# A change to a kernel

A Trainium2 kernel in raw Bass. Each change is traced through the code before it is run; then its result is given, and at the end why.

## The inputs

From the reference program:

~~~python
D_MODEL = 1024
BATCH = 1
SEQ = 512
DEPTH = 1
DA_HEADS = 8
DA_HEAD_DIM = 64
DA_V_DIM = 2 * DA_HEAD_DIM
DA_QK = DA_HEADS * 2 * DA_HEAD_DIM
DA_WIDTH = DA_HEADS * DA_V_DIM
DN_HEADS = 8
DN_KEY_DIM = 128
DN_VAL_DIM = 128
DN_QK = DN_HEADS * DN_KEY_DIM
DN_WIDTH = DN_HEADS * DN_VAL_DIM
DN_CONV = 4
DN_CHUNK = 64
MEM_LEN = 256
CA_HEADS = 4
CA_HEAD_DIM = 256
CA_WIDTH = CA_HEADS * CA_HEAD_DIM
N_BRANCH = 3
BRANCH_WIDTH = 1024
D_FF = 4 * D_MODEL
REL_BUCKETS = 32
REL_MAX_EXACT = 16
REL_MAX_DIST = 128
Q_BLOCK = 128
EPS = 1e-6
IN_SPLITS = (DA_QK, DA_QK, DA_WIDTH,
             DN_QK, DN_QK, DN_WIDTH, DN_WIDTH,
             DN_HEADS, DN_HEADS,
             CA_WIDTH,
             N_BRANCH * D_MODEL)
IN_WIDTH = sum(IN_SPLITS)
SPLIT_IDX = tuple(int(i) for i in np.cumsum(IN_SPLITS)[:-1])
kernel_name = "hybrid_diffattn_gdn_memxattn_gated_merge"
_drawn_inputs = setup_inputs
def setup_inputs(seed: int = 0) -> dict:
    key = jax.random.key(seed)
    ks = jax.random.split(key, 24)
    nrm = jax.random.normal
    f32 = jnp.float32
    return {
        "x": nrm(ks[0], (BATCH, SEQ, D_MODEL), f32),
        "mem": nrm(ks[1], (BATCH, MEM_LEN, D_MODEL), f32),
        "rel_bias": 0.5 * nrm(ks[2], (REL_BUCKETS, DA_HEADS), f32),
        "w_in": nrm(ks[3], (DEPTH, D_MODEL, IN_WIDTH), f32) * D_MODEL ** -0.5,
        "conv_w": nrm(ks[4], (DEPTH, DN_CONV, 2 * DN_QK + DN_WIDTH), f32) * DN_CONV ** -0.5,
        "dn_a_log": jnp.log(jax.random.uniform(ks[5], (DEPTH, DN_HEADS), f32, 1.0, 16.0)),
        "dn_dt_bias": 0.1 * nrm(ks[6], (DEPTH, DN_HEADS), f32),
        "dn_norm_g": 1.0 + 0.1 * nrm(ks[7], (DEPTH, DN_VAL_DIM), f32),
        "da_lambda": 0.1 * nrm(ks[8], (DEPTH, 4, DA_HEAD_DIM), f32),
        "da_subln_g": 1.0 + 0.1 * nrm(ks[9], (DEPTH, DA_V_DIM), f32),
        "mem_norm_g": 1.0 + 0.1 * nrm(ks[10], (DEPTH, D_MODEL), f32),
        "w_mem_kv": nrm(ks[11], (DEPTH, D_MODEL, 2 * CA_WIDTH), f32) * D_MODEL ** -0.5,
        "w_branch": nrm(ks[12], (DEPTH, N_BRANCH, BRANCH_WIDTH, D_MODEL), f32) * BRANCH_WIDTH ** -0.5,
        "w_out": nrm(ks[13], (DEPTH, D_MODEL, D_MODEL), f32) * D_MODEL ** -0.5,
        "ln_mix_pre": 1.0 + 0.1 * nrm(ks[14], (DEPTH, D_MODEL), f32),
        "ln_mix_post": 1.0 + 0.1 * nrm(ks[15], (DEPTH, D_MODEL), f32),
        "ln_ff_pre": 1.0 + 0.1 * nrm(ks[16], (DEPTH, D_MODEL), f32),
        "ln_ff_post": 1.0 + 0.1 * nrm(ks[17], (DEPTH, D_MODEL), f32),
        "w_ff1": nrm(ks[18], (DEPTH, D_MODEL, D_FF), f32) * D_MODEL ** -0.5,
        "w_ff2": nrm(ks[19], (DEPTH, D_FF, D_MODEL), f32) * D_FF ** -0.5,
    }
def setup_inputs(seed=0):
    import zlib
    import numpy as np
    out = dict(_drawn_inputs(seed))
    spreads = {}
    factors = {'dn_dt_bias': 36.675,
     'mem_norm_g': 4.746,
     'dn_a_log': 3.177,
     'dn_norm_g': 4.55,
     'da_subln_g': 2.768}
    for name, (base, spread) in spreads.items():
        noise = np.random.default_rng([zlib.crc32(name.encode()), seed]).standard_normal(out[name].shape)
        drawn = base * np.exp(spread * noise) if base else spread * noise
        out[name] = __import__('jax').numpy.asarray(drawn.astype(out[name].dtype))
    for name, factor in factors.items():
        out[name] = (out[name] * factor).astype(out[name].dtype)
    return out
~~~

## The kernel

This version passes the check below. Parts that the changes do not touch are left out, as marked.

~~~python
import math
from contextlib import ExitStack
import numpy as np
import concourse.bass as bass
from concourse import mybir
F32 = mybir.dt.float32
F32R = mybir.dt.float32r
I32 = mybir.dt.int32
ALU = mybir.AluOpType
ACT = mybir.ActivationFunctionType
AX_X = mybir.AxisListType.X
P = 128
D = 1024
S = 512
KT = D // P
ST = S // P
MEM = 256
MT = MEM // P
DFF = 4 * D
HA, DA = 8, 64
HB = 8
HC = 4
EPS = 1e-6
LAM_INIT = 0.8 - 0.6 * math.exp(-0.3 * 0)
BUCKETS, MAX_EXACT, MAX_DIST = 32, 16, 128
SPAN = 3 * P
NEG = -1e30
NM = 7
COL = {"aq": 0, "ak": D, "av": 2 * D, "dq": 3 * D, "dk": 4 * D, "dv": 5 * D, "dz": 6 * D,
       "ba": 7 * D, "cq": 7 * D + 2 * HB, "gate": 8 * D + 2 * HB}
RAW, SPL, WIDE = 3, 3, 5
C_ID, C_UPTO, C_AFTER, C_MASK0, C_CAUS = 0, 1, 2, 3, 3 + NM
NCONST = 4 + NM
PC_PRE, PC_MEM, PC_FF = 0, 8, 16
PC_SUB, PC_DNG = 24, 25
PC_CONV = 26
PC_ALOG = PC_CONV + 96
PC_DTB = PC_ALOG + HB
PC_LAM = PC_DTB + HB
PC_POST = PC_LAM + 4 * DA
NPAR = PC_POST + 2 * KT
PARTS = {"mv": "A", "cs": "AD", "ct": "A", "cv": "A", "av": "A", "as0": "A", "as1": "AD", "at": "A",
# ... lines 43 to 46 left out
PE_US = {"dE": 1.79, "dL": 1.79, "dA": 1.79, "dU": 1.79, "dW": 1.79, "T1": 0.55, "Za": 0.55, "Wb": 1.05, "Z5": 0.55, "W5": 0.9, "Zl": 1.2, "Wl": 1.2, "sa": 0.45,
         "sb": 1.35, "cs": 3.44, "cv": 3.43, "as0": 1.3, "as1": 1.35, "at": 1.09, "ap": 2.24, "av": 0.44, "ay": 0.44}
ACT_US = {"dL": 1.6, "Wb": 0.45, "Z5": 0.45, "W5": 2.1, "Zl": 0.62, "sb": 0.45, "cs": 2.9, "as0": 2.3, "as1": 2.9, "at": 1.5, "ap": 0.65,
          "av": 0.65, "ay": 0.75}
DVE_US = {"dv": 1.3, "dk": 7.8, "dq": 6.5, "dqT": 1.3, "dL": 2.9, "dA": 1.9, "T1": 0.5, "Za": 0.5, "Wb": 0.6, "W5": 0.5, "Wl": 0.8, "sa": 0.5, "sb": 0.8,
          "sb_last": 7.2, "dO": 1.4}
POOL_US = {"dk": 2.0, "dkT": 2.0, "dkb": 2.0, "dL": 2.5, "dA": 4.5}
MAX_US = {"cs": 1.7, "as0": 3.2, "as1": 3.6}
SCALE_US = {"cs": 1.7, "as1": 5.8, "ap": 6.0}
HOP, MARGIN = 0.2, 0.5
ISSUE_US = {"T1": 2.4, "Za": 2.4, "Wb": 4.6, "Z5": 1.2, "W5": 1.7}
ORDER = [("conv", 0), ("z", 0), ("gate", 1), ("mem", 0), ("cq", 0), ("gate", 1), ("cq", 1), ("conv", 1),
# ... lines 59 to 61 left out
def attn_steps():
    out = [("mv", 0), ("mv", 1)]
    for h in range(HC):
        out += [("cs", h), ("ct", h), ("cv", h)]
    for h in range(HA):
        out += [("av", h), ("as0", h), ("as1", h), ("at", h), ("ap", h), ("ay", h)]
    return out
# ... lines 69 to 81 left out
def vector_before(step):
    kind, p, c = step
    return {"dq": ("dv", p, 0), "dE": ("dv", p, 0), "dkT": ("dk", p, 0), "dkb": ("dk", p, 0), "dL": ("dk", p, 0),
            "T1": ("dL", p, 0), "dqT": ("dL", p, 0), "dA": ("dL", p, 0), "dqd": ("dqT", p, 0)}.get(kind)
def scalar_before(step):
    kind, p, c = step
    if kind == "Za":
        return ("dkb", p, 0) if c == 1 else ("dqd", p, 0) if c == 2 else ("Wb", p, c - 2)
    return {"T1": ("dkb", p, 0), "Z5": ("Wb", p, 3), "Zl": ("Z5", p, 5)}.get(kind)
def pool_before(step):
    kind, p, c = step
    return {("dE", 0): ("dk", p, 0), ("dW", 0): ("dkb", p, 0), ("sb", 0): ("dA", p, 0),
            ("Za", 1): ("dL", p, 0), ("dU", 0): ("dA", p, 0)}.get((kind, c))
# ... lines 95 to 104 left out
                      "cq": [("cq", 2 * n + i) for i in range(2)],
                      "head": [(k, n) for k in ("aq", "ak", "av")]}[kind]
    need_free = {}
    for p in range(1, HB // 2):
        for i in range(2):
            for k in ("dv", "dk", "dq"):
                need_free[(k, 2 * p + i)] = (k, p - 1, 0)
            need_free[("dz", 2 * p + i)] = ("dO", p - 1, 0)
    for j in range(2 * HC):
        need_free[("cq", j)] = ("mv", 1) if j < 4 else ("cs", j // 2 - 2)
    for h in range(HA):
        for k in ("aq", "ak", "av"):
            need_free[(k, h)] = ("cv", HC - 1) if h < 2 else ("as1" if k != "av" else "av", h - 2)
    return tiles, need_free
FIRST = 6
PE_AT = {3: (("rows", ST),), 4: (("rows", ST + 1), ("ba_rows",)), 5: (("ba",),), 6: (("bias",),), 11: (("decay",),)}
ACT_AT = {4: (("ba",),), 5: (("beta",),), 6: (("bias",),), 11: (("decay",),)}
DVE_AT = {5: (("beta_in",),), 7: (("beta",),)}
SP_AT = {9: (("bias", 0),)}
def first_order():
    order = {e: [] for e in ("PE", "ACT", "DVE", "POOL", "SP")}
    for n in range(2 * FIRST):
        t = n // 2
        for e, at in (("PE", PE_AT), ("ACT", ACT_AT), ("DVE", DVE_AT), ("SP", SP_AT)):
            order[e] += at.get(n, ())
        order["PE"].append(("main", t, KT // 2 * (n % 2), KT // 2 * (n % 2 + 1)))
        if n % 2 and t < FIRST - 1:
            order["ACT"] += [("evac", t), ("hi", t + SPL)]
            order["DVE"] += [("lo", t + SPL), ("conv", t)]
            order["SP"].append(("load", t + RAW))
        elif n % 2 == 0 and t:
            order["ACT"].append(("fin", t - 1))
            order["DVE"].append(("fin", t - 1))
    return order
# ... lines 139 to 151 left out
    last = {t: ("PE", "main", t) + parts[t][-1] for t in range(n_mix)}
    busy, needs, queue = {}, {}, {}
    def add(engine, family, item, us, deps):
        key = (engine,) + item
        busy[key], needs[key] = us, [d for d in deps if d is not None]
        queue.setdefault(engine, {}).setdefault(family, []).append(key)
# ... lines 158 to 203 left out
        after = scalar_before(s)
        j = i if after is None else d_idx[after] + 1
        deps = [("ACT", "delta", j) for j in range(j) if "A" in PARTS[delta[j][0]]][-1:]
        after = vector_before(s)
# ... lines 208 to 216 left out
        mm = ("PE", "delta", i)
# ... lines 218 to 314 left out
    for half in range(2):
# ... lines 316 to 318 left out
def counts(steps, part):
    out = [0]
    for s in steps:
        out.append(out[-1] + (part in PARTS[s[0]]))
    return out
def kinds_before(steps, names):
    out = [0]
    for s in steps:
        out.append(out[-1] + (s[0] in names))
    return out
def view(ap, dims, offset=0):
    return bass.AP(tensor=ap.tensor, offset=ap.offset + offset, ap=[list(ap.ap[0])] + [list(d) for d in dims])
def along(ap, n):
    return view(ap, [list(ap.ap[1]), [0, n]])
def over(ap, m):
    return view(ap, [[0, m], list(ap.ap[1])])
def flat(ap3):
    return ap3.rearrange("p a b -> p (a b)")
def build(nc, weights, x, mem, w_ba, params, consts, onehot, relb, post_g, y_dram, gate_dram, f_dram, frep_dram, out):
    TILES, N_MIX, ORDER_OF, NEED_FREE = plan_tiles()
    NT = len(TILES)
    ATTN, DELTA = attn_steps(), delta_steps()
# ... lines 341 to 352 left out
    SC_A = DA ** -0.5
    SC_C = (D // HC) ** -0.5
    with ExitStack() as ctx:
        def sem(name):
            return ctx.enter_context(nc.semaphore(name))
        def sb_in(c):
            return lambda name, shape, dt=F32: c.enter_context(nc.sbuf_tensor(name, shape, dt))
        sb = sb_in(ctx)
        acc = ctx.enter_context(nc.psum_tensor("acc", [P, 2, 512], F32))
        ps_a = ctx.enter_context(nc.psum_tensor("ps_a", [P, 3, 512], F32))
        ps_d = ctx.enter_context(nc.psum_tensor("ps_d", [P, 3, 512], F32))
# ... lines 364 to 375 left out
        n_hi = sm("n_hi", [P, KT, S], F32R)
        n_lo = sm("n_lo", [P, KT, S], F32R)
        strip = sm("strip", [P, HA, 2 * P])
        beta = sm("beta", [P, HB, ST])
# ... lines 380 to 399 left out
        ba = sf("ba", [P, 6, HB, ST])
# ... lines 401 to 404 left out
        B = {n: sd_("d_" + n, [P, 8, P]) for n in names}
        Q, SCR, K, KB, V, QT, QDT, KTT, KBT, ET, LT, AT, TT = (B[n] for n in names)
        TF, U, WT, O = QT, Q, SCR, LT
        HP = (slice(0, P // 2), slice(P // 2, P))
        QB = P // 4
        BLK = [slice(q * QB, (q + 1) * QB) for q in range(4)]
        def part_of(buf, n, width=QB):
            return flat(buf[:])[:, n * 256:n * 256 + 8 * width].rearrange("p (a b) -> p a b", b=width)
        X0, LD = part_of(KBT, 0), part_of(KBT, 1)
        XS = flat(SCR[:]).rearrange("p (l a b) -> p l a b", l=4, b=QB)
        TP, TN, TR = (part_of(TT, n) for n in range(3))
# ... lines 416 to 480 left out
        rows = sb_in(part)("rows", [P, 2, D])
# ... lines 482 to 486 left out
        n2_hi = sl("n2_hi", [P, KT, S], F32R)
        n2_lo = sl("n2_lo", [P, KT, S], F32R)
# ... lines 489 to 496 left out
        hi_ready = sem("hi_ready")
        lo_ready = sem("lo_ready")
        tile_used = sem("tile_used")
# ... lines 500 to 512 left out
        su_lo2 = sem("su_lo2")
        su_tr = sem("su_tr")
        su_full = sem("su_full")
        su_hi = sem("su_hi")
        su_lo = sem("su_lo")
        ba_split = sem("ba_split")
        ba_rows = sem("ba_rows")
# ... lines 520 to 575 left out
        n2h = sem("n2h")
        n2l = sem("n2l")
# ... lines 578 to 585 left out
        LAMS, LAME, NLAM = smd[:, 2:4], smd[:, 4:6], smd[:, 6:7]
# ... lines 587 to 591 left out
        BR = (2, 0, 1)
        N_BR = 3 * KT
        GSUB, GDN = smd[:, 7:8], smd[:, 8:9]
# ... lines 595 to 599 left out
        N_SU = ST + MT
        POOL_ROWS = (0, 2, 4, 5)
# ... lines 602 to 605 left out
        def t_bank(kt, q):
            return {0: q * P, 1: 512 + q * P, 2: 1024 + q * P, 3: 512}[kt]
        def t_pack(kt, q):
            return t_bank(kt, q) if kt != 2 else 1024 + (q - 2) * P
        LATE = []
# ... lines 611 to 615 left out
        L_F1 = [32, 56]
        L_F2 = [48, 72]
        T_OUT = LATE[N_BR][1]
        T_WIDE = T_OUT + SPL
# ... lines 620 to 623 left out
        def hi_of_tile(t):
            return w_hi[:, slot[t]] if slot[t] < SPL else wx_hi[:, slot[t] - SPL]
        def lo_of_tile(t):
            return w_lo[:, slot[t]] if slot[t] < SPL else wx_lo[:, slot[t] - SPL]
        def split_after(r):
            t0, k = LATE[r][1:]
            n = SPL if r < N_BR else WIDE
            a = t0 + n if r != N_BR else T_WIDE
            return range(a, min(t0 + k + n, NT))
        def tiles_of(n):
            return LATE[n][1] if n < len(LATE) else NT
        EXP_KINDS = ("cs", "as0", "as1")
        def small_out(bank, rows=slice(0, P)):
            return ps_d[rows, bank, 0:256].rearrange("p (a b) -> p a b", b=QB)
        def mid_out(bank, rows):
            return ps_d[rows, bank].rearrange("p (a b) -> p a b", b=P // 2)
        def row_parts(j):
            if j < ST:
                return n_hi[:, :, j * P:(j + 1) * P], n_lo[:, :, j * P:(j + 1) * P]
            return m_hi[:, :, (j - ST) * P:(j - ST + 1) * P], m_lo[:, :, (j - ST) * P:(j - ST + 1) * P]
        H, HF = 5, 4
        HALF = (slice(0, S // 2), slice(S // 2, S))
        OUT_PARTS = ([(m, slice(0, S)) for m in range(KT - H)] + [(m, HALF[0]) for m in range(KT - H, KT)]
                     + [(m, HALF[1]) for m in range(KT - H, KT)])
        sums_before = [sum(0 < m < KT - 1 for m, _ in OUT_PARTS[:e]) for e in range(len(OUT_PARTS) + 1)]
        SUMS = (0, sums_before[-1])
        def result_bank(r):
            if r == N_BR + KT - 1:
                return ps_a[:, 2]
            if L_F1[0] <= r < L_F1[0] + HF:
                return (ps_d[:, 2], ps_a[:, 2], acc[:, 0], acc[:, 1])[r - L_F1[0]]
            return acc[:, r % 2]
        trio = [ps_a, ps_d, acc]
        from_f, back = (lambda i: trio[i % 3]), (lambda i: trio[(0, 1, 1, 0)[i]])
        def two(ps):
            return flat(ps[:])[:, 0:1024]
        def blocks(ap):
            return ap.rearrange("p (a b) -> p a b", b=P)
        @block.sync
        def _(sp):
# ... lines 664 to 668 left out
            def load(t):
                if t < NT:
                    if t >= RAW:
                        sp.wait_ge(lo_ready, t - RAW + 1)
                    sp.dma_start(w_raw[:, t % RAW], weights[t]).then_inc(ld[t % RAW], 16)
            load(0)
# ... lines 675 to 680 left out
            sp.dma_start(relb_sb, relb).then_inc(in_relb, 16)
            def bias(step):
                if step == 0:
                    sp.wait_ge(f_sb, 1)
                    sp.dma_start(f_dram, f_row).then_inc(f_out, 16)
                elif step == 1:
                    sp.wait_ge(f_out, 16)
                    sp.dma_start(frep_dram, bass.AP(tensor=f_dram.tensor, offset=f_dram.offset,
                                                    ap=[[SPAN, HA], [0, P], [1, SPAN]])).then_inc(f_rep, 16)
                elif step == 2:
                    sp.wait_ge(f_rep, 16)
                    sp.dma_start(strip[:], bass.AP(tensor=frep_dram.tensor, offset=frep_dram.offset + P - 1,
                                                   ap=[[SPAN - 1, P], [P * SPAN, HA], [1, 2 * P]])).then_inc(strip_in, 16)
            def load_gate(r):
                if r >= 2:
                    sp.wait_ge(gated, r - 1)
                else:
                    sp.wait_ge(g_out, 16 * KT)
                    sp.wait_ge(a_mm, len(ATTN))
                sp.dma_start(g_in[:, r % 2], gate_dram[LATE[r][0][1]]).then_inc(gin[r % 2], 16)
            def store_gate(t):
                sp.wait_ge(gs_ready, n_gate[t] + 1)
                sp.dma_start(gate_dram[TILES[t][1]], gate_st[:]).then_inc(g_out, 16)
            def store_attn(i):
                kind, h = ATTN[i]
                sp.wait_ge(a_act, aA[i + 1])
                if kind == "cv":
                    sp.dma_start(y_dram[2, :, 2 * h:2 * h + 2], y_st[:]).then_inc(y_out, 16)
                else:
                    sp.dma_start(y_dram[0, :, h], y_st[:, 0]).then_inc(y_out, 16)
            def store_delta(i):
                p = DELTA[i][1]
                sp.wait_ge(d_dve, dD[i + 1])
                sp.dma_start(y_dram[1, :, 2 * p:2 * p + 2],
                             flat(ET[:]).rearrange("p (a b) -> p a b", a=2)).then_inc(yb_out, 16)
            def reload(kk):
                if kk == 0:
                    sp.wait_ge(y_out, 16 * n_spill[-1])
                if kk >= 2:
                    sp.wait_ge(yl_ready, kk - 1)
                sp.dma_start(y_st[:, kk % 2], y_dram[BR[0], :, kk]).then_inc(y_pre[kk % 2], 16)
# ... lines 722 to 725 left out
            for r, (tile, t0, k) in enumerate(LATE):
                if r < N_BR:
                    load(t0 + RAW + 1)
                if r == 0:
                    sp.wait_ge(yb_out, 16 * (HB // 2))
                    sp.wait_ge(g_out, 16 * len(gate_tiles))
                    sp.wait_ge(tile_used, N_MIX)
                    sp.wait_ge(acc_free, N_MIX)
                if r < N_BR:
# ... lines 735 to 740 left out
                if r == N_BR:
                    sp.wait_ge(tile_used, tiles_of(N_BR))
                    sp.wait_ge(mxl_ready, KT)
                    for t in range(t0 + RAW + 1, t0 + RAW + WIDE):
# ... lines 745 to 755 left out
        def _(pool):
            nc.gpsimd.memset(ones[:], 1.0).then_inc(ones_set, 1)
            nc.gpsimd.memset(conv_x[:, :, 0:3], 0.0).then_inc(pad_set, 1)
            for j in POOL_ROWS:
                pool.wait_ge(su_hi, j + 1)
                hi, lo = row_parts(j)
                nc.gpsimd.tensor_tensor(lo, full[:, j % 4], hi.bitcast(F32), ALU.subtract).then_inc(su_lo, 1)
            def delta(i):
                kind, p, lv = DELTA[i]
# ... lines 765 to 787 left out
            def y_lo_tile(b, kk):
                pool.wait_ge(yh_ready, b * KT + kk + 1)
                src = y_raw[:, kk % 2] if b else y_st[:, kk % 2]
                nc.gpsimd.tensor_tensor(y_lo[b][:, kk], src, y_hi[b][:, kk].bitcast(F32),
                                        ALU.subtract).then_inc(yl_ready, 1)
            def scale_gate(t):
                pool.wait_ge(acc_free, t + 1)
                nc.gpsimd.tensor_scalar(gate_st[:], gate_st[:], 0.5, 0.5, ALU.mult, ALU.add).then_inc(gs_ready, 1)
# ... lines 796 to 798 left out
            def sum_out(e):
                m, cols = OUT_PARTS[e]
                if 0 < m < KT - 1:
                    pool.wait_ge(sqs_ok, e + 1)
                    if sums_before[e]:
                        pool.wait_ge(sqs_sum, sums_before[e])
                    nc.gpsimd.tensor_tensor(ssum[:, cols], ssum[:, cols], sqs[:, m % 2, cols], ALU.add).then_inc(sqs_sum, 1)
            def sum_f(m):
                if 0 < m < KT - 1:
                    pool.wait_ge(sqs_ok, len(OUT_PARTS) + m + 1)
                    if m > 1:
                        pool.wait_ge(sqs_sum, SUMS[1] + m - 1)
                    nc.gpsimd.tensor_tensor(ssum[:], ssum[:], sqs[:, m % 2], ALU.add).then_inc(sqs_sum, 1)
# ... lines 812 to 832 left out
        def _(act):
            def split_hi(t):
                if t < NT:
                    act.wait_ge(ld[t % RAW], 16 * (t // RAW + 1))
                    if ahead[t] is not None:
                        act.wait_ge(tile_used, ahead[t] + 1)
                    nc.scalar.copy(hi_of_tile(t), w_raw[:, t % RAW]).then_inc(hi_ready, 1)
            def square(j):
                if j < ST:
                    act.wait_ge(in_x[j], 16)
                else:
                    act.wait_ge(in_mem, 16)
                if j:
                    act.wait_ge(su_sq, j)
                nc.scalar.activation(p_a_scr, x_tok[:, j] if j < ST else m_tok[:, j - ST], ACT.Square,
                                     accum_out=sml[:, j:j + 1]).then_inc(su_sq, 1)
            def row_hi(j):
                act.wait_ge(su_full, j + 1)
                nc.scalar.copy(row_parts(j)[0], full[:, j % 4]).then_inc(su_hi, 1)
            for j in range(ST):
                square(j)
            for j in (2, 3):
                act.wait_ge(su_rms, 1)
                nc.scalar.mul(x_tok[:, j], x_tok[:, j], sml[:, 8 + j:9 + j]).then_inc(su_norm2, 1)
            split_hi(0)
            for j in range(ST):
                row_hi(j)
                if j in (1, 3):
                    split_hi((j + 1) // 2)
            for j in range(ST, N_SU):
                square(j)
            for j in range(ST, N_SU):
                row_hi(j)
            def bias_values():
                act.wait_ge(f_mm, 1)
                nc.scalar.mul(f_row, ps_a[0:HA, 0, 0:SPAN], 1.0 / SC_A).then_inc(f_sb, 1)
            def beta_and_decay():
                act.wait_ge(lam_sum, 1)
                nc.scalar.activation(LAME, LAMS, ACT.Exp).then_inc(lam_exp, 1)
                act.wait_ge(ba_dve, 1)
                nc.scalar.activation(ba[:, 0], ba[:, 0], ACT.Tanh, scale=0.5)
                nc.scalar.activation(ba[:, 2], ba[:, 2], ACT.Exp)
                nc.scalar.activation(ealog, par[:, PC_ALOG:PC_ALOG + HB], ACT.Exp).then_inc(ba_act, 1)
            def evacuate(t):
                kind, j = TILES[t]
                bank = acc[:, t % 2]
                act.wait_ge(tile_used, t + 1)
                free = NEED_FREE.get(TILES[t])
                if free in a_idx:
# ... lines 882 to 911 left out
            def finish(t):
                if t in n_conv:
                    n = n_conv[t]
                    act.wait_ge(cy_ready, n + 1)
                    nc.scalar.activation(conv_x[:, n % 2, 3:3 + S], conv_y[:, n % 2], ACT.Tanh,
                                         scale=0.5).then_inc(ct_ready, 1)
                else:
                    n = n_z[t]
                    if n:
                        act.wait_ge(z_ready, n)
                    act.wait_ge(acc_free, t + 1)
                    nc.scalar.activation(z_t[:], zs[:, n % 2], ACT.Tanh, scale=0.5).then_inc(zt_ready, 1)
# ... lines 924 to 959 left out
            def delta(i):
# ... lines 961 to 988 left out
                last.then_inc(d_act, 1)
            def decay():
                act.wait_ge(g_mm, 1)
                for m, dst in enumerate((e_in, e_tail, e_all)):
                    last = nc.scalar.activation(flat(dst[:]), ps_d[:, 2, m * 32:(m + 1) * 32], ACT.Exp)
                last.then_inc(g_exp, 1)
            def ba_copy():
                act.wait_ge(ba_rows, 1)
                nc.scalar.copy(ba_T[0:2 * HB], ps_a[0:2 * HB, 2]).then_inc(ba_sb, 1)
            act_work = {"evac": evacuate, "hi": split_hi, "fin": finish, "delta": delta, "attn": attn, "decay": decay,
# ... lines 999 to 1001 left out
            def out_part(e):
# ... lines 1003 to 1006 left out
                else:
                    act.wait_ge(tile_used, tiles_of(N_BR + m + 1))
                if m == 0:
                    act.wait_ge(mxl_ready, KT)
# ... lines 1011 to 1014 left out
                bank = result_bank(N_BR + m)[:, cols]
                nc.scalar.activation(sqs[:, m % 2, cols] if m else ssum[:], bank, ACT.Square).then_inc(sqs_ok, 1)
                nc.scalar.mul(f_T[:, m, cols], bank, par[:, PC_POST + m:PC_POST + m + 1]).then_inc(o_ev, 1)
            def square_row(i):
                act.wait_ge(h1_ok, i + 1)
                if i:
                    act.wait_ge(ss2, i)
                nc.scalar.activation(junk[:], h1[:, i], ACT.Square, accum_out=sml[:, 100 + i:101 + i]).then_inc(ss2, 1)
            def scale_row(i):
                act.wait_ge(hg_ok, i + 1)
                act.wait_ge(rs2, i // 2 + 1)
                nc.scalar.mul(rows[:, i % 2], rows[:, i % 2], sml[:, 108 + i:109 + i]).then_inc(n2n, 1)
            def row_hi2(i):
                act.wait_ge(tr2, i + 1)
                nc.scalar.copy(n2_hi[:, :, i * P:(i + 1) * P], blocks(two(back(i)))).then_inc(n2h, 1)
            T_F1 = LATE[L_F1[0]][1]
            def between():
# ... lines 1032 to 1054 left out
            def square_hidden(f):
                act.wait_ge(relu_ok, f + 1)
                if f >= 2:
                    act.wait_ge(hl_ok, f - 1)
                nc.scalar.activation(sq[:, f % 2], relu[:, f % 2], ACT.Square).then_inc(sq_ok, 1)
            def square_f(m):
                act.wait_ge(f_ev, KT + m + 1)
                if m == 0:
                    act.wait_ge(ss_mm, 2)
                if m > 2:
                    act.wait_ge(sqs_sum, SUMS[1] + m - 2)
                nc.scalar.activation(sqs[:, m % 2] if m else ssum[:], f_T[:, m], ACT.Square).then_inc(sqs_ok, 1)
                nc.scalar.mul(f_T[:, m], f_T[:, m], par[:, PC_POST + KT + m:PC_POST + KT + m + 1]).then_inc(fg_ok, 1)
# ... lines 1068 to 1081 left out
        def _(dve):
            n_own = [0]
            def link(ins):
                n_own[0] += 1
                ins.then_inc(vch, 1)
                dve.wait_ge(vch, n_own[0])
            V_ = nc.vector
            def rsqrt(dst, src, tmp, last_to=None):
                link(V_.tensor_scalar(tmp.bitcast(I32), src.bitcast(I32), 1, None, ALU.logical_shift_right))
                link(V_.tensor_scalar(dst.bitcast(I32), tmp.bitcast(I32), -1.0, float(0x5f3759df), ALU.mult, ALU.add))
                for n in range(3):
                    link(V_.tensor_tensor(tmp, dst, dst, ALU.mult))
                    link(V_.scalar_tensor_tensor(out=tmp, in0=tmp, scalar=-0.5, in1=src, op0=ALU.mult, op1=ALU.mult))
                    ins = V_.scalar_tensor_tensor(out=dst, in0=tmp, scalar=1.5, in1=dst, op0=ALU.add, op1=ALU.mult)
                    if n == 2 and last_to is not None:
                        ins.then_inc(last_to, 1)
                    else:
                        link(ins)
            def split_lo(t):
                if t < NT:
                    dve.wait_ge(hi_ready, t + 1)
                    V_.tensor_tensor(lo_of_tile(t), w_raw[:, t % RAW], hi_of_tile(t).bitcast(F32),
                                     ALU.subtract).then_inc(lo_ready, 1)
            def rms_of_two(j, last_to=None):
                v, r, tm = sml[:, j:j + 2], sml[:, 8 + j:10 + j], sml[:, 16 + j:18 + j]
                dve.wait_ge(su_sq, j + 2)
                link(V_.tensor_scalar(v, v, 1.0 / D, EPS, ALU.mult, ALU.add))
                rsqrt(r, v, tm, last_to)
            def normalise(j):
                rows_in = x_tok[:, j] if j < ST else m_tok[:, j - ST]
                V_.tensor_scalar(rows_in, rows_in, sml[:, 8 + j:9 + j], None, ALU.mult).then_inc(su_norm, 1)
            def gain(j):
                dve.wait_ge(su_tr, j + 1)
                if j >= 4:
                    dve.wait_ge(su_lo, 1)
                    dve.wait_ge(su_lo2, 1)
                g = par[:, PC_PRE:PC_PRE + KT] if j < ST else par[:, PC_MEM:PC_MEM + KT]
                V_.tensor_tensor(full[:, j % 4], blocks(two(side[j % 2])), along(g, P), ALU.mult).then_inc(su_full, 1)
            def row_lo(j):
                dve.wait_ge(su_hi, j + 1)
                hi, lo = row_parts(j)
                V_.tensor_tensor(lo, full[:, j % 4], hi.bitcast(F32), ALU.subtract).then_inc(su_lo2, 1)
            rms_of_two(0)
            normalise(0)
            normalise(1)
            rms_of_two(2, su_rms)
            dve.wait_ge(in_par, 16)
            gain(0)
            gain(1)
            split_lo(0)
            gain(2)
            row_lo(1)
            gain(3)
            split_lo(1)
            row_lo(3)
            split_lo(2)
            rms_of_two(ST)
            for j in range(ST, N_SU):
                normalise(j)
            for j in range(ST, N_SU):
                gain(j)
            dve.wait_ge(in_ba, 16)
            link(V_.tensor_copy(wb_hi[:], w_ba_sb[:]))
            V_.tensor_tensor(wb_lo[:], w_ba_sb[:], wb_hi[:].bitcast(F32), ALU.subtract).then_inc(ba_split, 1)
            lamv = par[:, PC_LAM:PC_LAM + 4 * DA].rearrange("p (a b d) -> p a b d", a=2, b=2)
            link(V_.tensor_tensor(lam_prod, lamv[:, :, 0], lamv[:, :, 1], ALU.mult))
            V_.reduce_sum(LAMS, lam_prod, AX_X).then_inc(lam_sum, 1)
            V_.tensor_scalar(GSUB, par[:, PC_SUB:PC_SUB + 1], 1.0 - LAM_INIT, None, ALU.mult)
            V_.tensor_scalar(GDN, par[:, PC_DNG:PC_DNG + 1], 0.5, None, ALU.mult)
            def beta_and_decay_inputs():
                dve.wait_ge(ba_mm, 1)
                bav = ps_a[:, 2, 0:ST * 2 * HB].rearrange("p (c h) -> p h c", c=ST)
                V_.tensor_copy(ba[:, 0], bav[:, 0:HB])
                link(V_.tensor_tensor(ba[:, 1], bav[:, HB:2 * HB], along(par[:, PC_DTB:PC_DTB + HB], ST), ALU.add))
                link(V_.tensor_scalar(ba[:, 2], ba[:, 1], -1.0, None, ALU.mult))
                V_.tensor_tensor(ba[:, 2], ba[:, 2], ba[:, 1], ALU.min).then_inc(ba_dve, 1)
            def beta_and_decay():
                dve.wait_ge(lam_exp, 1)
# ... lines 1160 to 1261 left out
            def scale_by_norm(buf, mul, add, factor):
                link(V_.tensor_tensor(SCR[:], buf[:], buf[:], ALU.mult))
                link(V_.reduce_sum(ssd, SCR[:], AX_X))
                link(V_.tensor_scalar(ssd, ssd, mul, add, ALU.mult, ALU.add))
                rsqrt(rsd, ssd, tmd)
                if factor != 1.0:
                    link(V_.tensor_scalar(rsd, rsd, factor, None, ALU.mult))
                return V_.tensor_tensor(buf[:], buf[:], along(rsd, P), ALU.mult)
# ... lines 1270 to 1327 left out
            def reload_hi(kk):
                dve.wait_ge(y_pre[kk % 2], 16 * (kk // 2 + 1))
                if kk == 0:
                    dve.wait_ge(a_mm, len(ATTN))
                V_.tensor_copy(y_hi[0][:, kk], y_st[:, kk % 2]).then_inc(yh_ready, 1)
# ... lines 1333 to 1336 left out
            def y_hi_tile(n):
                dve.wait_ge(y_in[n % 2], 16 * (n // 2 + 1))
                if n == KT:
                    dve.wait_ge(tile_used, tiles_of(KT))
                V_.tensor_copy(y_hi[1 + n // KT][:, n % KT], y_raw[:, n % 2]).then_inc(yh_ready, 1)
            def rms_of_f(n, i, cnt, sums):
                v, r, tm = sml[:, 96 + i:96 + i + cnt], sml[:, 116 + i:116 + i + cnt], sml[:, 120 + i:120 + i + cnt]
                dve.wait_ge(ss_mm, n)
                link(V_.tensor_scalar(v, sums[:, i:i + cnt], 1.0 / D, EPS, ALU.mult, ALU.add))
                rsqrt(r, v, tm)
            def norm_row(u, i):
                dve.wait_ge(tr_f, u * ST + i + 1)
                V_.scalar_tensor_tensor(out=h1[:, i], in0=two(from_f(i)), scalar=sml[:, 116 + i:117 + i],
                                        in1=h1[:, i], op0=ALU.mult, op1=ALU.add).then_inc(h1_ok, 1)
            def gain_row(i):
                dve.wait_ge(in_post, 16)
                if i >= 2:
                    dve.wait_ge(tr2, i - 1)
                dve.wait_ge(h1_ok, i + 1)
                V_.tensor_tensor(rows[:, i % 2], h1[:, i], post[:], ALU.mult).then_inc(hg_ok, 1)
            def rms_of_rows(j):
                v, r, tm = sml[:, 100 + 2 * j:102 + 2 * j], sml[:, 108 + 2 * j:110 + 2 * j], sml[:, 124:126]
                dve.wait_ge(ss2, 2 * j + 2)
                link(V_.tensor_scalar(v, v, 1.0 / D, EPS, ALU.mult, ALU.add))
                rsqrt(r, v, tm, last_to=rs2)
            def row_lo2(i):
                dve.wait_ge(n2h, i + 1)
                c = slice(i * P, (i + 1) * P)
                V_.tensor_tensor(n2_lo[:, :, c], blocks(two(back(i))), n2_hi[:, :, c].bitcast(F32),
                                 ALU.subtract).then_inc(n2l, 1)
            for r, (tile, t0, k) in enumerate(LATE):
                if 1 <= r <= 2 * KT:
                    y_hi_tile(r - 1)
                bank = result_bank(r)
                if r < N_BR:
                    b, m = r // KT, r % KT
                    dve.wait_ge(tile_used, tiles_of(r + 1))
                    dve.wait_ge(gin[r % 2], 16 * (r // 2 + 1))
                    if b == 0:
                        V_.tensor_tensor(mix_acc[:, m], bank, g_in[:, r % 2], ALU.mult).then_inc(gated, 1)
                    else:
                        V_.tensor_tensor(g_tmp[:], bank, g_in[:, r % 2], ALU.mult).then_inc(gated, 1)
                        dve.wait_ge(gated, r + 1)
                        ins = V_.tensor_tensor(mix_acc[:, m], mix_acc[:, m], g_tmp[:], ALU.add)
# ... lines 1381 to 1414 left out
                elif tile[0] == "f1":
                    f = tile[1]
                    dve.wait_ge(tile_used, tiles_of(r + 1))
                    if f >= 2:
                        dve.wait_ge(sq_ok, f - 1)
                    V_.tensor_scalar(relu[:, f % 2], bank, 0.0, None, ALU.max).then_inc(relu_ok, 1)
                    dve.wait_ge(sq_ok, f + 1)
                    V_.tensor_copy(h_hi[:, f % 16], sq[:, f % 2]).then_inc(hh_ok, 1)
                    for t in split_after(r):
                        split_lo(t)
                elif tile[0] == "f2":
                    dve.wait_ge(tile_used, tiles_of(r + 1))
                    m = tile[1] % KT
                    if r < L_F2[0] + KT:
                        V_.tensor_copy(f_T[:, m], bank).then_inc(f_ev, 1)
                    else:
                        V_.tensor_tensor(f_T[:, m], f_T[:, m], bank, ALU.add).then_inc(f_ev, 1)
                    for t in split_after(r):
                        split_lo(t)
# ... lines 1434 to 1437 left out
        def _(pe):
            mm = nc.tensor.matmul
            def transpose_rows(j):
                if j in (2, 3):
                    pe.wait_ge(su_norm2, j - 1)
                else:
                    pe.wait_ge(su_norm, j + 1 if j < 2 else j - 1)
                if j >= 2:
                    pe.wait_ge(su_full, j - 1)
                src = x_tok[:, j] if j < ST else m_tok[:, j - ST]
                for m in range(KT):
                    last = nc.tensor.transpose(side[j % 2][:, m // 4, (m % 4) * P:(m % 4 + 1) * P],
                                               src[:, m * P:(m + 1) * P], ident)
                last.then_inc(su_tr, 1)
            def beta_and_decay_rows():
                pe.wait_ge(ba_split, 1)
                dst = ps_a[0:2 * HB, 2]
                for k in range(KT):
                    mm(dst, wb_hi[:, k], n_hi[:, k], start=k == 0, stop=False)
                    mm(dst, wb_hi[:, k], n_lo[:, k], start=False, stop=False)
                    last = mm(dst, wb_lo[:, k], n_hi[:, k], start=False, stop=k == KT - 1)
                last.then_inc(ba_rows, 1)
            def beta_and_decay():
                pe.wait_ge(ba_sb, 1)
                for c in range(ST):
                    last = nc.tensor.transpose(ps_a[:, 2, c * 2 * HB:(c + 1) * 2 * HB],
                                               ba_T[0:2 * HB, c * P:(c + 1) * P], ident[0:2 * HB, 0:2 * HB])
                last.then_inc(ba_mm, 1)
            def bias_values():
                pe.wait_ge(in_oh, 16)
                pe.wait_ge(in_relb, 16)
                pe.wait_ge(su_full, N_SU)
                pe.wait_ge(su_lo, len(POOL_ROWS))
                mm(ps_a[0:HA, 0, 0:SPAN], relb_sb, onehot_sb, start=True, stop=True).then_inc(f_mm, 1)
            def keep_awake(n):
                for _ in range(n):
                    mm(acc[:, 0, 0:P], ones[:], ones[:], start=True, stop=True)
            pe.wait_ge(ones_set, 1)
            keep_awake(30)
            pe.wait_ge(in_id, 16)
            for j in range(ST):
                transpose_rows(j)
            keep_awake(18)
            def weight_tile(bank, t, ks, hi_of, lo_of, start, stop, k_wait=None):
                for k in ks:
                    if k_wait is not None:
                        k_wait(k)
                    wh, wl = hi_of_tile(t)[:, k], lo_of_tile(t)[:, k]
                    mm(bank, wh, hi_of(k), start=start and k == 0, stop=False)
                    mm(bank, wh, lo_of(k), start=False, stop=False)
                    last = mm(bank, wl, hi_of(k), start=False, stop=stop and k == KT - 1)
                return last
            def first_tiles(c, t):
                pe.wait_ge(su_lo, c + 1)
                pe.wait_ge(su_lo2, c + 1)
                pe.wait_ge(lo_ready, t + 1)
                cols = HALF[c]
                last = weight_tile(acc[:, t, cols], t, range(KT), lambda k: n_hi[:, k, cols],
                                   lambda k: n_lo[:, k, cols], True, True)
                if c:
                    last.then_inc(tile_used, 1)
            def main_part(t, k0, k1):
                kind = TILES[t][0]
                if t < 2:
                    half = k0 // (KT // 2)
                    if t == 0:
                        first_tiles(0, half)
                    if half == 1:
                        first_tiles(1, t)
                    return
                if k0 == 0:
                    pe.wait_ge(lo_ready, t + 1)
                    pe.wait_ge(acc_free, t - 1)
                ks = range(k0, k1)
                if kind in ("mk", "mv"):
                    pe.wait_ge(su_lo, len(POOL_ROWS))
                    last = weight_tile(acc[:, t % 2, 0:MEM], t, ks, lambda k: m_hi[:, k], lambda k: m_lo[:, k], True, True)
                else:
                    last = weight_tile(acc[:, t % 2], t, ks, lambda k: n_hi[:, k], lambda k: n_lo[:, k], True, True)
                if k1 == KT:
                    last.then_inc(tile_used, 1)
            def attn(i):
                kind, h = ATTN[i]
                if i:
# ... lines 1522 to 1573 left out
            def delta(i):
# ... lines 1575 to 1646 left out
                last.then_inc(d_mm, 1)
            def decay():
                pe.wait_ge(g_ready, 1)
                pe.wait_ge(in_cst, 16)
                pe.wait_ge(ones_set, 1)
                for m, w in enumerate((cst[:, C_UPTO, :], cst[:, C_AFTER, :], ones[:])):
                    last = mm(ps_d[:, 2, m * 32:(m + 1) * 32], w, flat(gdec[:]), start=True, stop=True)
                last.then_inc(g_mm, 1)
# ... lines 1655 to 1658 left out
            def sum_over_partitions(tiles, dst):
                for i in tiles:
                    c = slice(i * P, (i + 1) * P)
                    mm(dst[:, i:i + 1], ssum[:, c], ones[:, 0:1], start=True, stop=False)
                    last = mm(dst[:, i:i + 1], sqs[:, (KT - 1) % 2, c], ones[:, 0:1], start=False, stop=True)
                last.then_inc(ss_mm, 1)
            def transpose_f(u, i):
                if i == 3:
                    pe.wait_ge(h1_ok, u * ST + 1)
                for m in range(KT):
                    last = nc.tensor.transpose(from_f(i)[:, m // 4, (m % 4) * P:(m % 4 + 1) * P],
                                               f_T[:, m, i * P:(i + 1) * P], ident)
                last.then_inc(tr_f, 1)
            def out_half_tile(c, m):
                t = LATE[N_BR + m][1]
                cols = HALF[c]
                if c == 0:
                    pe.wait_ge(lo_ready, t + 1)
                    if m < KT - 1:
                        pe.wait_ge(o_ev, m - 1)
                elif m < KT - H + 2 or m == KT - 1:
                    pe.wait_ge(o_ev, min(m + 3, KT))
                else:
                    pe.wait_ge(o_ev, m - 2 + H + 1)
                last = weight_tile(result_bank(N_BR + m)[:, cols], t, range(KT), lambda k: mx_hi[:, k, cols],
                                   lambda k: mx_lo[:, k, cols], True, True)
                last.then_inc(tile_used if c else out_half, 1)
            def first_f1_half(c, j):
                t = LATE[L_F1[0]][1] + j
                cols = HALF[c]
                pe.wait_ge(n2l, 2 * c + 2)
                pe.wait_ge(lo_ready, t + 1)
                last = weight_tile(result_bank(L_F1[0] + j)[:, cols], t, range(KT), lambda k: n2_hi[:, k, cols],
                                   lambda k: n2_lo[:, k, cols], True, True)
                if c == 1:
                    last.then_inc(tile_used, 1)
            def row_back(i):
                pe.wait_ge(n2n, i + 1)
                pe.wait_ge(h1_ok, {0: 1, 1: 2, 2: 2, 3: 4}[i])
                if i == 2:
                    pe.wait_ge(n2l, 2)
                for m in range(KT):
                    last = nc.tensor.transpose(back(i)[:, m // 4, (m % 4) * P:(m % 4 + 1) * P],
                                               rows[:, i % 2, m * P:(m + 1) * P], ident)
                last.then_inc(tr2, 1)
            def between():
                M0 = KT - H
                for m in range(M0, KT):
                    out_half_tile(0, m)
# ... lines 1708 to 1722 left out
                sum_over_partitions((2, 3), ps_a[:, 2])
                pe.wait_ge(n2l, 1)
                transpose_f(0, 3)
                first_f1_half(0, 0)
# ... lines 1727 to 1734 left out
            for r, (tile, t0, k) in enumerate(LATE):
# ... lines 1736 to 1749 left out
                else:
                    pe.wait_ge(f_ev, r - 1 - L_F2[0] if r - 2 < L_F1[1] else r - 1 - L_F2[1] + KT)
                if tile[0] == "br":
                    b = r // KT
                    hi_of, lo_of = (lambda k, b=b: y_hi[b][:, k]), (lambda k, b=b: y_lo[b][:, k])
                    if r % KT == 0:
                        k_wait = lambda k, b=b: pe.wait_ge(yl_ready, KT * b + k + 1)
                elif tile[0] == "out":
                    hi_of, lo_of = (lambda k: mx_hi[:, k]), (lambda k: mx_lo[:, k])
                    if r == N_BR:
                        k_wait = lambda k: pe.wait_ge(mxl_ready, k + 1)
                elif tile[0] == "f1":
                    hi_of, lo_of = (lambda k: n2_hi[:, k]), (lambda k: n2_lo[:, k])
                for j in range(k):
                    t = t0 + j
                    pe.wait_ge(lo_ready, t + 1)
                    if tile[0] == "f2":
                        g = TILES[t][1] // KT
                        o = (g % 2) * KT
                        hi_of, lo_of = (lambda k, o=o: h_hi[:, o + k]), (lambda k, o=o: h_lo[:, o + k])
                        if r in L_F2:
                            k_wait = lambda k, g=g: pe.wait_ge(hl_ok, g * KT + k + 1)
                    last = weight_tile(bank, t, range(KT), hi_of, lo_of, j == 0, j == k - 1, k_wait)
                    if j < k - 1:
                        last.then_inc(tile_used, 1)
                last.then_inc(tile_used, 1)
            pe.wait_ge(sqs_sum, SUMS[1] + KT - 2)
            pe.wait_ge(sqs_ok, len(OUT_PARTS) + KT)
# ... lines 1778 to 1781 left out
def _consts():
    i = np.arange(P)
    c = np.zeros((P, NCONST, P), np.float32)
    c[:, C_ID] = np.eye(P)
    c[:, C_UPTO] = i[:, None] <= i[None, :]
    c[:, C_AFTER] = i[:, None] > i[None, :]
    for n in range(NM):
        b = 2 ** n
        c[:, C_MASK0 + n] = ((i[None, :] // (2 * b) == i[:, None] // (2 * b)) & (i[None, :] // b % 2 == 1)
                             & (i[:, None] // b % 2 == 0))
    c[:, C_CAUS] = np.where(i[None, :] > i[:, None], NEG, 0.0)
    return c
def _onehot():
    dist = np.maximum(2 * P - 1 - np.arange(SPAN), 0)
    nf = np.maximum(dist, 1).astype(np.float32)
    large = MAX_EXACT + (np.log(nf / np.float32(MAX_EXACT)) / np.float32(math.log(MAX_DIST / MAX_EXACT))
                         * np.float32(BUCKETS - MAX_EXACT)).astype(np.int32)
    bucket = np.where(dist < MAX_EXACT, dist, np.minimum(large, BUCKETS - 1))
    o = np.zeros((BUCKETS, SPAN), np.float32)
    o[bucket, np.arange(SPAN)] = 1.0
    o[BUCKETS - 1] -= 1.0
    return o
def kernel(**inputs):
# ... lines 1805 to 1848 left out
    ins = [nc.dram_tensor(k, v.shape, F32, kind="ExternalInput").ap() for k, v in arrays.items()]
    y_dram = nc.dram_tensor("y_scratch", (3, P, KT, S), F32, kind="Internal").ap()
    gate_dram = nc.dram_tensor("gate_scratch", (3 * KT, P, S), F32, kind="Internal").ap()
    f_dram = nc.dram_tensor("bias_scratch", (HA, SPAN), F32, kind="Internal").ap()
    frep_dram = nc.dram_tensor("bias_rows", (HA, P, SPAN), F32, kind="Internal").ap()
    out = nc.dram_tensor("out", (S, D), F32, kind="ExternalOutput").ap()
# ... lines 1855 to 1858 left out
~~~

## The check

Each version is built for the chip and then run in the instruction-level simulator with its race detector on. The run must end, and the outputs must be finite and agree with the reference within bounds. A version can fail by a data race, a semaphore race, a deadlock, NaN or inf, wrong values, a read of memory that it has not written, or a refusal by the build. The simulator fills memory that was never written with NaN and refuses most reads of bytes that still belong to an earlier tile. The race detector takes semaphore waits and drains, with what follows from them, as order. Queue order serves between TensorE's matmuls and transposes, except in the row-tile case below; on another engine it does not order a compute instruction's write after an earlier compute instruction's read, whatever the distance. It also counts as data races, when nothing orders them, two engines on one PSUM bank and 32-partition quadrant, reads included; two matmuls from different row tiles of one tiling mode into one bank and quadrant; and two Pool instructions in which different Q7 cores both read or both write the same 16 partitions, the cores being counted from each operand's start partition. A wait on an engine's compute instruction covers its earlier compute instructions. Most reads of SBUF or PSUM bytes last written under another tensor's name are refused, padding included.

## Change 1, to the kernel above

~~~diff
--- before.py
+++ after.py
@@ -117,9 +117,9 @@
             need_free[(k, h)] = ("cv", HC - 1) if h < 2 else ("as1" if k != "av" else "av", h - 2)
     return tiles, need_free
 FIRST = 6
-PE_AT = {3: (("rows", ST),), 4: (("rows", ST + 1), ("ba_rows",)), 5: (("ba",),), 6: (("bias",),), 11: (("decay",),)}
-ACT_AT = {4: (("ba",),), 5: (("beta",),), 6: (("bias",),), 11: (("decay",),)}
-DVE_AT = {5: (("beta_in",),), 7: (("beta",),)}
+PE_AT = {4: (("rows", ST),), 5: (("rows", ST + 1), ("ba_rows",)), 6: (("ba",),), 7: (("bias",),), 11: (("decay",),)}
+ACT_AT = {5: (("ba",),), 6: (("beta",),), 7: (("bias",),), 11: (("decay",),)}
+DVE_AT = {6: (("beta_in",),), 8: (("beta",),)}
 SP_AT = {9: (("bias", 0),)}
 def first_order():
     order = {e: [] for e in ("PE", "ACT", "DVE", "POOL", "SP")}
@@ -851,14 +851,18 @@
                 nc.scalar.copy(row_parts(j)[0], full[:, j % 4]).then_inc(su_hi, 1)
             for j in range(ST):
                 square(j)
-            for j in (2, 3):
+            def normalise(j):
                 act.wait_ge(su_rms, 1)
                 nc.scalar.mul(x_tok[:, j], x_tok[:, j], sml[:, 8 + j:9 + j]).then_inc(su_norm2, 1)
             split_hi(0)
-            for j in range(ST):
-                row_hi(j)
-                if j in (1, 3):
-                    split_hi((j + 1) // 2)
+            split_hi(1)
+            normalise(2)
+            row_hi(0)
+            row_hi(1)
+            normalise(3)
+            row_hi(2)
+            row_hi(3)
+            split_hi(2)
             for j in range(ST, N_SU):
                 square(j)
             for j in range(ST, N_SU):
@@ -1129,10 +1133,10 @@
             gain(0)
             gain(1)
             split_lo(0)
+            row_lo(1)
+            split_lo(1)
             gain(2)
-            row_lo(1)
             gain(3)
-            split_lo(1)
             row_lo(3)
             split_lo(2)
             rms_of_two(ST)
@@ -1475,9 +1479,10 @@
             pe.wait_ge(ones_set, 1)
             keep_awake(30)
             pe.wait_ge(in_id, 16)
-            for j in range(ST):
-                transpose_rows(j)
+            transpose_rows(0)
+            transpose_rows(1)
             keep_awake(18)
+            transpose_rows(2)
             def weight_tile(bank, t, ks, hi_of, lo_of, start, stop, k_wait=None):
                 for k in ks:
                     if k_wait is not None:
@@ -1487,23 +1492,51 @@
                     mm(bank, wh, lo_of(k), start=False, stop=False)
                     last = mm(bank, wl, hi_of(k), start=False, stop=stop and k == KT - 1)
                 return last
-            def first_tiles(c, t):
-                pe.wait_ge(su_lo, c + 1)
-                pe.wait_ge(su_lo2, c + 1)
-                pe.wait_ge(lo_ready, t + 1)
+            def high_high(bank, t, hi_of):
+                for k in range(KT):
+                    mm(bank, hi_of_tile(t)[:, k], hi_of(k), start=k == 0, stop=False)
+            def low_high(bank, t, hi_of):
+                for k in range(KT):
+                    mm(bank, lo_of_tile(t)[:, k], hi_of(k), start=False, stop=False)
+            def high_low(bank, t, lo_of):
+                for k in range(KT):
+                    last = mm(bank, hi_of_tile(t)[:, k], lo_of(k), start=False, stop=k == KT - 1)
+                return last
+            def first_tiles(c, t, operands):
                 cols = HALF[c]
-                last = weight_tile(acc[:, t, cols], t, range(KT), lambda k: n_hi[:, k, cols],
-                                   lambda k: n_lo[:, k, cols], True, True)
-                if c:
-                    last.then_inc(tile_used, 1)
+                if operands == "hi hi":
+                    pe.wait_ge(su_hi, 2 * c + 2)
+                    pe.wait_ge(hi_ready, t + 1)
+                    high_high(acc[:, t, cols], t, lambda k: n_hi[:, k, cols])
+                elif operands == "lo hi":
+                    pe.wait_ge(lo_ready, t + 1)
+                    low_high(acc[:, t, cols], t, lambda k: n_hi[:, k, cols])
+                else:
+                    pe.wait_ge(su_lo, c + 1)
+                    pe.wait_ge(su_lo2, c + 1)
+                    last = high_low(acc[:, t, cols], t, lambda k: n_lo[:, k, cols])
+                    if c:
+                        last.then_inc(tile_used, 1)
             def main_part(t, k0, k1):
                 kind = TILES[t][0]
                 if t < 2:
                     half = k0 // (KT // 2)
-                    if t == 0:
-                        first_tiles(0, half)
-                    if half == 1:
-                        first_tiles(1, t)
+                    if t == 0 and half == 0:
+                        first_tiles(0, 0, "hi hi")
+                        first_tiles(0, 0, "lo hi")
+                        transpose_rows(3)
+                    elif t == 0:
+                        first_tiles(0, 1, "hi hi")
+                        first_tiles(0, 0, "hi lo")
+                        first_tiles(0, 1, "lo hi")
+                        first_tiles(0, 1, "hi lo")
+                    elif half == 0:
+                        for n in range(2):
+                            first_tiles(1, n, "hi hi")
+                            first_tiles(1, n, "lo hi")
+                    else:
+                        first_tiles(1, 0, "hi lo")
+                        first_tiles(1, 1, "hi lo")
                     return
                 if k0 == 0:
                     pe.wait_ge(lo_ready, t + 1)
@@ -1686,10 +1719,17 @@
             def first_f1_half(c, j):
                 t = LATE[L_F1[0]][1] + j
                 cols = HALF[c]
-                pe.wait_ge(n2l, 2 * c + 2)
+                bank = result_bank(L_F1[0] + j)[:, cols]
                 pe.wait_ge(lo_ready, t + 1)
-                last = weight_tile(result_bank(L_F1[0] + j)[:, cols], t, range(KT), lambda k: n2_hi[:, k, cols],
-                                   lambda k: n2_lo[:, k, cols], True, True)
+                if j == 0:
+                    pe.wait_ge(n2h, 2 * c + 2)
+                    high_high(bank, t, lambda k: n2_hi[:, k, cols])
+                    low_high(bank, t, lambda k: n2_hi[:, k, cols])
+                    pe.wait_ge(n2l, 2 * c + 2)
+                    last = high_low(bank, t, lambda k: n2_lo[:, k, cols])
+                else:
+                    last = weight_tile(bank, t, range(KT), lambda k: n2_hi[:, k, cols],
+                                       lambda k: n2_lo[:, k, cols], True, True)
                 if c == 1:
                     last.then_inc(tile_used, 1)
             def row_back(i):
~~~

### Trace

1. The hunks, in order.
 - `PE_AT`, `ACT_AT`, `DVE_AT`: the rows/ba/bias entries move one index later. On PE, `("rows", ST)` goes 3→4, `("rows", ST + 1)` and `ba_rows` 4→5, `ba` 5→6, `bias` 6→7. Semaphores met include su_tr, su_norm, su_full, ba_*.
 - ACT prelude: `split_hi(1)` moves up, `normalise(2)`, `normalise(3)` interleave with `row_hi`, and `split_hi(2)` comes after `row_hi(3)`. Touches x_tok, w_hi, n_hi, su_norm2, su_hi, hi_ready.
 - DVE prelude: `row_lo(1)`, `split_lo(1)` move ahead of `gain(2)`. Touches n_lo, w_lo, full, su_lo2, lo_ready.
 - PE prelude: rows 0, 1, keep_awake, row 2; row 3 moves into `main_part`.
 - PE `first_tiles`: the products are regrouped into three passes, in acc banks 0 and 1, column halves 0:256 and 256:512.
 - PE `first_f1_half`: passes for j == 0 with an n2h wait; for j > 0 the n2l wait goes.

2. ACT prelude, first half. After squares 0..3 (su_sq = 4), `split_hi(0)` and `split_hi(1)` need ld[0] and ld[1] at 16; whether `ahead[0..2]` is None is in a left-out line, but those tiles were split before any tile_used in the old text too. `normalise(2)` waits `su_rms` ≥ 1. DVE gives that at the end of `rms_of_two(2, su_rms)`, which waits only su_sq ≥ 4. `row_hi(0)` and `row_hi(1)` wait su_full 1 and 2, given by `gain(0)`, `gain(1)` on su_tr 1 and 2. PE issues rows 0 and 1 first, on su_norm 1 and 2. No cycle so far.

3. Row 2 and row 3. `transpose_rows(2)` waits su_norm2 ≥ 1 and su_full ≥ 1; it rewrites side[0], whose reader was `gain(0)`, and su_full = 1 covers that. `transpose_rows(3)` waits su_norm2 ≥ 2 and su_full ≥ 2. ACT reaches `normalise(3)` after `row_hi(1)`, which needs su_full 2 only. Before row 3, PE passes `first_tiles(0, 0, "hi hi")` (su_hi ≥ 2, hi_ready ≥ 1) and "lo hi" (lo_ready ≥ 1). DVE runs `split_lo(0)` after `gain(1)`, then `row_lo(1)` on su_hi ≥ 2, `split_lo(1)` on hi_ready ≥ 2, `gain(2)` on su_tr 3, `gain(3)` on su_tr 4. Every wait is met.

4. Lo counts for the halves. POOL_ROWS = (0, 2, 4, 5), so su_lo = 1 means row 0 and 2 means row 2; DVE row_lo(1), row_lo(3) make su_lo2 = 1, 2. "hi lo" with c = 0 waits 1 and 1 (rows 0, 1); c = 1 waits 2 and 2 (rows 2, 3). "hi hi" waits su_hi 2 or 4, as does the following "lo hi" through PE queue order. The "lo hi" pass for t = 1 waits lo_ready ≥ 2. Reads are covered.

5. Do the split passes let one group's start clear another's bits? The Trainium skill's PSUM page states that a first matmul clears the whole 2 KiB bank's bits on its quadrants. Bank 0: c = 0 runs hi hi, lo hi, then hi lo (after bank 1's hi hi) and is complete before c = 1 starts. Bank 1: c = 0 finishes in the n = 1 part, and c = 1 starts in the n = 2 part. No bank holds two open groups; the row 3 transposes go to `side`, whose definition is left out, and `gain` reads it as a separate two-bank buffer. Closed by order.

6. The moved table, run through `first_order`. At index n the entries of `PE_AT` are appended before `("main", n // 2, ...)`. New PE sequence:
 n = 0, 1: main of t = 0, both halves. n = 2, 3: main of t = 1.
 n = 4: `rows 4`, then `main(2, 0, 4)`.
 n = 5: `rows 5`, `ba_rows`, then `main(2, 4, 8)`.
 Old sequence: rows 4 at n = 3, rows 5 at n = 4, hence both ahead of `main(2, 0, 4)`.

7. Does anything in `main(2, 0, 4)` need rows 5? With t = 2 and k0 = 0 it executes `pe.wait_ge(lo_ready, t + 1)`, that is 3, and `pe.wait_ge(acc_free, t - 1)`, that is 1. lo_ready 3 comes from `split_lo(2)`, which sits before the mem rows on DVE and needs hi_ready 3 from `split_hi(2)` after `row_hi(3)`; it is met. acc_free 1 needs tile 0 evacuated from acc bank 0.

8. Where can that evacuation sit? `evacuate(t)` is ACT work (`act.wait_ge(tile_used, t + 1)`); its increment line is left out. ACT's table work begins only after its prelude, which ends with `for j in range(ST, N_SU): row_hi(j)`, j = 4 and 5. `row_hi(5)` waits su_full ≥ 6. That is `gain(5)` on DVE, which waits `su_tr` ≥ 6. su_tr 6 comes from the sixth `transpose_rows`, that is rows 5, now queued on PE behind `main(2, 0, 4)`.

9. Row 4 first: PE issues rows 4 at n = 4 on su_norm ≥ 3 and su_full ≥ 3; DVE `normalise(4)` follows `rms_of_two(4)` on su_sq ≥ 6, given by ACT squares 4 and 5. `gain(4)` then makes su_full 5 and `row_hi(4)` passes. So ACT stops exactly at `row_hi(5)`, DVE exactly at `gain(5)`, and PE at acc_free ≥ 1.

10. Could another engine raise acc_free? DVE is stopped in its own prelude at `gain(5)`, before any table work. Pool cannot reach PSUM, and its `scale_gate` only waits on acc_free; DMA cannot reach PSUM either (the Trainium skill's PSUM page says both). Could acc_free start at 1 or more by an early increment? `scale_gate` and `finish` wait `acc_free, t + 1` for tile t, and SP waits `acc_free, N_MIX`, so the count is one per evacuated tile. With nothing evacuated it is 0. Could the left-out part of `plan_tiles` reorder the first tiles? The printed `first_order` fixes their per-engine lists; an unseen reordering is not assumed.

11. The cycle: PE main(2, 0, 4) → acc_free 1 → ACT evacuate(0) → ACT row_hi(5) → su_full 6 → DVE gain(5) → su_tr 6 → PE rows 5, behind main(2, 0, 4). Each link is a blocking wait in a queue's program order, so it does not depend on timing.

12. Remaining places. `first_f1_half`: j = 0 waits n2h and then n2l for the same c, its group completing within the call; for j > 0 the cover depends on the j = 0 call of that c coming first, and the calls of `between` are partly left out. `gain(4)` overwriting full slot 0 still waits su_lo ≥ 1 and su_lo2 ≥ 1. Neither is reached before the stop.

13. Weighing: the regrouped matmuls, counts and bank bits close. The table shift puts the last memory row's transpose behind a tile that waits for ACT, while ACT waits for that row. The forecast is a deadlock at the start of tile 2, on every schedule.

Verdict before the run: it deadlocks (chance of passing: 4 in 100).

### Result

The version deadlocked.

~~~text
DeadlockException: Deadlock detected!
simulate(): machine quiescent with 31 timeline(s) still parked — deadlock:
  core 0 I-2703: parked on SemWait { wait: SyncWait { sync_type: semaphore, id: 128, ant_name: Some("su_tr"), wait_mode: sem_ge_imm, wait_value: Some(6), wait_reg: None }, receive_overhead_ns: 11 }
  core 0 I-5349: parked on SemWait { wait: SyncWait { sync_type: semaphore, id: 106, ant_name: Some("acc_free"), wait_mode: sem_ge_imm, wait_value: Some(1), wait_reg: None }, receive_overhead_ns: 29 }
  core 0 I-671: parked on SemWait { wait: SyncWait { sync_type: semaphore, id: 130, ant_name: Some("su_hi"), wait_mode: sem_ge_imm, wait_value: Some(6), wait_reg: None }, receive_overhead_ns: 35 }
  core 0 I-73: parked on SemWait { wait: SyncWait { sync_type: semaphore, id: 104, ant_name: Some("lo_read
~~~

## Trying a fix

Step 11 found this cycle. The message parks `su_tr` at 6 (`gain(5)`), `acc_free` at 1 (tile 2 on PE) and `su_hi` at 6 (Pool's row 5); it is cut at `lo_read`. The repair puts `("rows", ST + 1)` ahead of `main(2, 0, 4)`, keeping the other shifts.

~~~diff
--- before.py
+++ after.py
@@ -118,5 +118,5 @@
     return tiles, need_free
 FIRST = 6
-PE_AT = {4: (("rows", ST),), 5: (("rows", ST + 1), ("ba_rows",)), 6: (("ba",),), 7: (("bias",),), 11: (("decay",),)}
+PE_AT = {4: (("rows", ST), ("rows", ST + 1)), 5: (("ba_rows",),), 6: (("ba",),), 7: (("bias",),), 11: (("decay",),)}
 ACT_AT = {5: (("ba",),), 6: (("beta",),), 7: (("bias",),), 11: (("decay",),)}
 DVE_AT = {6: (("beta_in",),), 8: (("beta",),)}
~~~

Row 5 needs `su_norm` 4 and `su_full` 4, both given on DVE before `gain(4)` and without `acc_free`. `su_tr` then reaches 6, `gain(5)` and `row_hi(5)` finish, and ACT can evacuate tile 0. The `ba` chain meets its partners at indices 5, 6 and 8. Left are risks the stop hid: the unprinted calls of `first_f1_half` in `between`, where j > 0 relies on an earlier j = 0 call. They weigh little. Chance of passing: 86 in 100.

The patched version passed the check.

The run confirms that the printed cycle is gone and, in the simulator (the patched version was not run on a chip), that no hidden fault stopped it. The patch cures the fault and drops no wait. It gives up one shift: `("rows", ST + 1)` is back at index 4, so it no longer follows the first half of tile 2. The regrouped passes of `first_f1_half` were not tested alone.

## Why change 1 failed

A set of semaphore waits that closes through the queues' program order cannot be satisfied; the Trainium skill's page on hangs names that as a cause. Before the change the memory rows stood at indices 3 and 4 of `PE_AT`, both ahead of tile 2's first main part, the first on PE to wait for an evacuated bank. A chip would hang too, since the cycle does not depend on timing.

The trace in hindsight. The forecast was right. Steps 6 to 11 decided it, and they hold.

One remark needs correcting: step 12 ends "Neither is reached before the stop", but `gain(4)` is reached, as step 9 itself says. The verdict does not rest on it. Step 8 placed the evacuation after ACT's prelude although the ACT work loop and the acc_free increment are left out; the parked acc_free wait supports it. Step 10 leaned on `first_order` against the partly hidden `plan_tiles`, and the result bears that out.

Step 12 left the j > 0 calls of `first_f1_half` open. The failing run never gets that far; the patched version keeps those lines unchanged and passes, in the simulator.

To carry over. When work moves later in one engine's program order, check that each piece is still issued before the first wait on that engine whose signal depends on it, directly or through waits on other engines.
